# A change to a kernel

A Trainium2 kernel in Tile for eight cores. Each change is traced through the code before it is run; then its result is given, and at the end why.

## The inputs

From the reference program:

~~~python
D_MODEL = 1024
BATCH = 1
SEQ = 512
DEPTH = 1
D_MIX = D_MODEL
D_ATTN = D_MIX // 2
D_SSM = D_MIX - D_ATTN
ATTN_HEADS = 4
ATTN_QK_DIM = D_ATTN // (2 * ATTN_HEADS)
ATTN_V_DIM = D_ATTN // ATTN_HEADS
SSM_GROUP_WIDTH = 16
SSM_GROUPS = D_SSM // SSM_GROUP_WIDTH
SSM_STATE = 64
D_IN_PROJ = 3 * D_ATTN + D_SSM
N_EXPERTS = 32
TOP_K = 4
D_FF = D_MODEL
SWIGLU_LIMIT = 7.0
SWIGLU_ALPHA = 1.702
Q_BLOCK = 128
MOE_BLOCK = 128
RMS_EPS = 1e-6
DT_MIN = 1e-3
DT_MAX = 1e-1
MASK_VALUE = -1e30
kernel_name = 'hybrid_diffattn_s5_moe_block'
~~~

The reference program's inputs, by name, type and shape, before any split over the cores:

~~~text
x: bfloat16 [1, 512, 1024]
c: bfloat16 [1, 1024]
w_ada: bfloat16 [1, 1024, 6144]
b_ada: bfloat16 [1, 6144]
norm1_g: bfloat16 [1, 1024]
w_in: bfloat16 [1, 1024, 2048]
lq1: bfloat16 [1, 64]
lk1: bfloat16 [1, 64]
lq2: bfloat16 [1, 64]
lk2: bfloat16 [1, 64]
subln_g: bfloat16 [1, 128]
ssm_a_re: bfloat16 [1, 32, 64]
ssm_a_im: bfloat16 [1, 32, 64]
ssm_log_dt: bfloat16 [1, 32]
ssm_b_re: bfloat16 [1, 32, 64, 16]
ssm_b_im: bfloat16 [1, 32, 64, 16]
ssm_c_re: bfloat16 [1, 32, 16, 64]
ssm_c_im: bfloat16 [1, 32, 16, 64]
ssm_d: bfloat16 [1, 512]
w_glu: bfloat16 [1, 512, 512]
b_glu: bfloat16 [1, 512]
w_out: bfloat16 [1, 1024, 1024]
norm2_g: bfloat16 [1, 1024]
w_router: bfloat16 [1, 1024, 32]
b_router: bfloat16 [1, 32]
w1: bfloat16 [1, 32, 1024, 2048]
b1: bfloat16 [1, 32, 2048]
w2: bfloat16 [1, 32, 1024, 1024]
b2: bfloat16 [1, 32, 1024]
final_g: bfloat16 [1024]
~~~

## The kernel

This version passes the check below. Parts that the changes do not touch are left out, as marked.

~~~python
import math
import concourse.bass as bass
from concourse import mybir
A8 = ("core_a", "core_b", "hbm")
BF = mybir.dt.bfloat16
F32 = mybir.dt.float32
I32 = mybir.dt.int32
ACT = mybir.ActivationFunctionType
OP = mybir.AluOpType
AX = mybir.AxisListType
GROUPS = [list(range(8))]
NEG = -1.0e30
EPS = 1e-6
LAMBDA_INIT = 0.8 - 0.6 * math.exp(0.0)
def input_shard_spec():
    return {
        "w_ada": (None, None, A8),
        "b_ada": (None, A8),
        "ssm_a_re": (None, A8, None),
        "ssm_a_im": (None, A8, None),
        "ssm_log_dt": (None, A8),
        "ssm_b_re": (None, A8, None, None),
# ... lines 23 to 31 left out
def kernel(tc, ins, outs):
# ... lines 33 to 36 left out
    def sync_dep(later, earlier):
        tc.add_manual_dep(
            later.ins, earlier.ins.name,
            mybir.DependencyInfo(mybir.DependencyClass.Sync, mybir.DependencyReason.DATA),
            reason="pace loads",
        )
    vt, vs = nc.vector.tensor_tensor, nc.vector.tensor_scalar
    stt = nc.vector.scalar_tensor_tensor
    with (
        tc.sbuf_pool(name="ew", bufs=2) as ep,
        tc.sbuf_pool(name="keep", bufs=1) as kp,
    ):
        def psum_maker(pool, sizes):
            def make(dt=F32, tag="b"):
                if dt == F32:
                    return pool.tile([128, 512], F32, name="ps" + tag, tag=tag, bufs=sizes[tag])
                return pool.tile([128, 1024], BF, name="pb" + tag, tag=tag, bufs=sizes[tag])
            return make
        ident = kp.tile([128, 128], BF, name="ident")
        onesf = kp.tile([128, 128], F32, name="onesf")
        onesb = kp.tile([128, 128], BF, name="onesb")
        triu = kp.tile([128, 128], BF, name="triu")
        iotab = kp.tile([128, 128], BF, name="iotab")
        nhalf = kp.tile([128, 8], F32, name="nhalf")
        modT = kp.tile([128, 8, 6], F32, name="modT")
        vecs = kp.tile([128, 97], F32, name="vecs")
        x2h = kp.tile([128, 512], F32, name="x2h")
        g2h = kp.tile([128, 512], F32, name="g2h")
        fgh = kp.tile([128, 512], BF, name="fgh")
        b2x = kp.tile([68, 1024], BF, name="b2x")
        pre = kp.tile([128, 8, 512], BF, name="pre", tag="hall")
# ... lines 68 to 70 left out
        gR = kp.tile([128, 8, 4], F32, name="gR")
        def modvec(i):
            return modT[:].rearrange("p a b -> p (a b)")[:, i * 8:(i + 1) * 8]
        wt = {}
        def weight_in(e, pool):
            a = pool.tile([128, 8, 2048], BF, name="w1t", tag="w1t")
            wt[e, 0] = a
            src = ins["w1"][0, e].rearrange("(k p) f -> p k f", p=128)
            return [(a[:, 2 * c:2 * c + 2, :], src[:, 2 * c:2 * c + 2, :]) for c in range(4)]
        def weight_out(e, pool):
            b = pool.tile([128, 8, 1024], BF, name="w2t", tag="w2t")
            wt[e, 1] = b
            src = ins["w2"][0, e].rearrange("(k p) f -> p k f", p=128)
            return [(b[:, 4 * c:4 * c + 4, :], src[:, 4 * c:4 * c + 4, :]) for c in range(2)]
        def issue(chunks, after=None):
            for dst, src in chunks:
                d = nc.sync.dma_start(out=dst, in_=src)
                if after is not None:
                    sync_dep(d, after)
        ENG = mybir.EngineType
# ... lines 91 to 94 left out
        ):
            pst = psum_maker(ppa, {"a": 4, "b": 2, "c": 1, "y": 1})
            identf = ap.tile([128, 128], F32, name="identf")
            wrt = ap.tile([128, 8, 32], BF, name="wrt")
            brb = ap.tile([128, 32], BF, name="brb")
            brbc = ap.tile([128, 32], F32, name="brbc")
            qTr = ap.tile([128, 256], mybir.dt.float32r, name="qTr")
            kT = ap.tile([128, 512], mybir.dt.float32r, name="kT")
            uT = ap.tile([128, 512], BF, name="uT")
            vN = ap.tile([128, 4, 128], BF, name="vN")
            rx = ap.tile([128, 4], F32, name="rx")
            sp = ap.tile([128, 24, 2], F32, name="sp")
            dt_, are, rr, mag, phi, em, s1, c1, sh_, cm1, nr, ni, den, fr, fi, tA, tB, aim, tC, tD = [sp[:, i, :] for i in range(20)]
            cosT = ap.tile([128, 2, 512], BF, name="cosT")
            sinT = ap.tile([128, 2, 512], BF, name="sinT")
            bT = ap.tile([64, 512], BF, name="bT")
            cT = ap.tile([128, 3, 256], BF, name="cT")
            lamsl = ap.tile([128, 2], F32, name="lamsl")
            cbs = ap.tile([128, 768], BF, name="cbs")
            dsk = ap.tile([128, 1], F32, name="dsk")
            mrow = ap.tile([128, 2, 128], BF, name="mrow")
            g2s = ap.tile([128, 4], BF, name="g2s")
            azS = ap.tile([128, 8, 2, 128], BF, name="azS")
            PI = 3.1415925
            def rsq(out, in_, mean):
                vs(out=out, in0=in_, scalar1=mean, scalar2=EPS, op0=OP.mult, op1=OP.add)
                return nc.gpsimd.tensor_tensor(out=out, in0=out, in1=nhalf[:, 0:out.shape[-1]], op=OP.pow)
            with tc.sbuf_pool(name="p1", bufs=1) as p1:
                rowsC = p1.tile([8, 128], BF, name="rowsC")
                rowsA = p1.tile([6, 128], BF, name="rowsA")
                rowsB = p1.tile([14, 128], BF, name="rowsB", tag="rB")
                rows2 = p1.tile([70, 128], BF, name="rows2")
                ldt = p1.tile([2, 2], BF, name="ldt")
                wada = p1.tile([128, 8, 768], BF, name="wada", tag="wada")
                xs = p1.tile([128, 4, 1024], BF, name="xs", tag="xs")
                win = p1.tile([128, 8, 448], BF, name="win", tag="win")
                bn = p1.tile([128, 2, 2, 16], BF, name="bn")
                cn = p1.tile([128, 2, 64], BF, name="cn")
                lq = p1.tile([1, 4, 64], BF, name="lq")
                wsa = ins["w_ada"][0].rearrange("(k p) f -> p k f", p=128)
                wsrc = ins["w_in"][0].rearrange("(k p) f -> p k f", p=128)
                def load_x(c):
                    return nc.sync.dma_start(out=xs[:, 2 * c:2 * c + 2, :],
                                             in_=ins["x"][0, 256 * c:256 * c + 256].rearrange("(b p) f -> p b f", p=128))
# ... lines 139 to 144 left out
                dmy = p1.tile([128, 8], F32, name="dmy")
# ... lines 146 to 157 left out
                czt = p1.tile([128, 1024], BF, name="cz", tag="junk")
# ... lines 159 to 162 left out
                iotat = p1.tile([128, 512], F32, name="iotat")
                nc.gpsimd.iota(iotat[:], pattern=[[1, 512]], base=0, channel_multiplier=0,
                               allow_small_or_imprecise_dtypes=True)
                m2 = p1.tile([128, 2, 4], F32, name="m2")
# ... lines 167 to 178 left out
                cv = p1.tile([128, 8], F32, name="cv")
                chl = p1.tile([128, 8, 2], BF, name="chl")
                cth = p1.tile([128, 8], F32, name="cth")
# ... lines 182 to 186 left out
                mk = p1.tile([128, 4], F32, name="mk")
                pmk = p1.tile([128, 1], F32, name="pmk")
# ... lines 189 to 194 left out
                def gemv(g, ks):
                    for i in range(6):
                        for k in ks:
                            mi = nc.tensor.matmul(pm_[:, 6 * i + 2 * g:6 * i + 2 * g + 2], lhsT=wada[:, k, i * 128:(i + 1) * 128],
                                                  rhs=chl[:, k, :], start=(k == ks[0]), stop=(k == ks[-1]))
                    return mi
# ... lines 201 to 208 left out
                va = p1.tile([128, 6], F32, name="va")
# ... lines 210 to 217 left out
                phii = p1.tile([128, 2], I32, name="phii")
# ... lines 219 to 222 left out
                ca = p1.tile([128, 2], F32, name="ca")
                cai = p1.tile([128, 2], I32, name="cai")
# ... lines 225 to 234 left out
                vb = p1.tile([128, 14], F32, name="vb")
                ms_ = p1.tile([128, 6], F32, name="ms_")
# ... lines 237 to 244 left out
                slg = p1.tile([1, 128], BF, name="slg", tag="rB")
                late = []
                def load(out, in_):
                    late.append((out, in_))
# ... lines 249 to 265 left out
                wout = ep.tile([128, 8, 1024], BF, name="wout", tag="w2t")
# ... lines 267 to 271 left out
                load(out=brb[:], in_=ins["b_router"][0:1, :].to_broadcast([128, 32]))
                issue(late, msi)
                e0 = weight_in(0, ep) + weight_out(0, ep)
                issue([(fgh[:], ins["final_g"][bass.ds(hf * 512, 512)].rearrange("(o f) -> o f", o=1).to_broadcast([128, 512])),
                       (b2x[64:68, :], ins["b2"][0])])
                issue(e0[0:4])
                e1a = weight_in(1, ep)
                cys = {}
                def table(eng, j, off):
                    cy = p1.tile([128, 512], F32, name="cy", tag="cy", bufs=2)
                    cyi = p1.tile([128, 512], I32, name="cyi", tag="cyi", bufs=2)
                    eng.tensor_scalar(out=cy[:], in0=iotat[:], scalar1=phi[:, j:j + 1], scalar2=off, op0=OP.mult, op1=OP.add)
                    eng.tensor_copy(cyi[:], cy[:])
                    eng.tensor_tensor(out=cy[:], in0=cy[:], in1=cyi[:], op=OP.subtract)
                    cys[j, off] = cy
                def table_sin(j, off):
                    dst = cosT if off else sinT
                    nc.scalar.activation(dst[:, j, :], cys[j, off][:], ACT.Sin, scale=2 * PI)
                xT = p1.tile([128, 8, 512], BF, name="xT", tag="xT")
                a1 = p1.tile([128, 8], F32, name="a1")
                ssx = p1.tile([128, 4], F32, name="ssx")
                wmod = p1.tile([128, 8, 768], BF, name="wmod", tag="wada")
                whi, wlo, whu = wmod[:, :, 0:384], wmod[:, :, 384:640], wmod[:, :, 640:768]
                shl = p1.tile([128, 8, 2], BF, name="shl")
                pu = pst(tag="a")
                def square(b):
                    jk = p1.tile([128, 1024], BF, name="junk", tag="junk")
                    nc.scalar.activation(jk[:], xs[:, b, :], ACT.Square, accum_out=ssx[:, b:b + 1])
                def xpose(b):
                    pt = pst(BF)
                    for k in range(8):
                        nc.tensor.transpose(pt[:, k * 128:(k + 1) * 128], xs[:, b, k * 128:(k + 1) * 128], ident[:])
                    nc.vector.tensor_copy(xT[:, :, b * 128:(b + 1) * 128], pt[:].rearrange("p (k f) -> p k f", k=8))
                pwm = pst(tag="y")
                def warm(n, rhs=None):
                    for _ in range(n):
                        nc.tensor.matmul(pwm[:], lhsT=ident[:], rhs=onesb[:].unsqueeze(1).to_broadcast([128, 4, 128]) if rhs is None else rhs, start=True, stop=True)
# ... lines 309 to 324 left out
                bd = p1.tile([128, 4, 64], BF, name="bd")
# ... lines 326 to 354 left out
                shl2 = ap.tile([128, 8, 2], BF, name="shl2")
                nc.vector.tensor_copy(shl2[:, :, 0], modvec(3))
                vt(out=shl2[:, :, 1], in0=modvec(3), in1=shl2[:, :, 0], op=OP.subtract)
                rdg = p1.tile([128, 4, 128], F32, name="rdg", tag="rdg")
# ... lines 359 to 362 left out
                rbc = p1.tile([128, 512], F32, name="rbc")
# ... lines 364 to 370 left out
                def scale_hi(k):
                    nc.scalar.activation(whi[:, k, 0:256], win[:, k, 0:256], ACT.Copy, scale=a1[:, k:k + 1])
                def scale_lo(k):
                    stt(out=wlo[:, k, :], in0=win[:, k, 0:256], scalar=a1[:, k:k + 1], in1=whi[:, k, 0:256],
                        op0=OP.mult, op1=OP.subtract)
# ... lines 376 to 381 left out
                xq = p1.tile([128, 8, 256], BF, name="xq", tag="xq")
                nc.vector.tensor_copy(xq[:, :, 0:128], xT[:, :, bass.ds(hf * 128, 128)])
                nc.vector.tensor_copy(xq[:, :, 128:256], xT[:, :, bass.ds(384 - hf * 128, 128)])
                bt = p1.tile([128, 2, 2, 16], F32, name="bt")
# ... lines 386 to 396 left out
                qub = p1.tile([128, 2], F32, name="qub")
                uf = p1.tile([128, 512], F32, name="uf", tag="uf")
# ... lines 399 to 403 left out
                bu = [p1.tile([128, 2, 512], BF, name=f"bu{j}", tag="bu", bufs=2) for j in range(2)]
                pbu = {}
                def bu_mm(j, i, tag):
                    pbu[j, i] = pst(tag=tag)
                    nc.tensor.matmul(pbu[j, i][:], lhsT=bT[:, i * 256 + j * 128:i * 256 + (j + 1) * 128],
                                     rhs=uT[0:64, :], start=True, stop=True)
                def bu_copy(j, i):
                    nc.scalar.copy(bu[j][:, i, :], pbu[j, i][:])
                def kq(w, k, first, last):
                    nc.tensor.matmul(pk[:], lhsT=w[:, k, 128:256], rhs=xT[:, k, :], start=first, stop=last)
                    nc.tensor.matmul(pq[:, 0:256], lhsT=w[:, k, 0:128], rhs=xq[:, k, :], start=first, stop=last)
# ... lines 415 to 441 left out
                mma = p1.tile([128, 8, 512], BF, name="mma", tag="xs")
                mm = [mma[:, 0:4, :], mma[:, 4:8, :]]
                ww = [p1.tile([128, 2, 512], BF, name=f"ww{j}", tag="cyi", bufs=2) for j in range(2)]
                zz = [p1.tile([128, 2, 512], BF, name=f"zz{j}", tag=("junk", "rdg")[j]) for j in range(2)]
                def rotate(j, eng):
                    for o, (i, tab) in enumerate(((0, cosT), (1, sinT), (1, cosT), (0, sinT))):
                        eng.tensor_tensor(out=mm[j][:, o, :], in0=bu[j][:, i, :], in1=tab[:, j, :], op=OP.mult)
                        if o % 2:
                            eng.tensor_tensor(out=ww[j][:, o // 2, :], in0=mm[j][:, o - 1, :], in1=mm[j][:, o, :],
                                              op=OP.add if o == 1 else OP.subtract)
                def scan(j, i):
                    nc.vector.tensor_tensor_scan(out=zz[j][:, i, :], data0=mag[:, j:j + 1].to_broadcast([128, 512]),
                                                 data1=ww[j][:, i, :], initial=0.0, op0=OP.mult, op1=OP.add)
                PR = ((cosT, 0, 0), (sinT, 0, 2), (sinT, 1, 1), (cosT, 1, 2))
                def emit(j, i, eng):
                    tab, z, cm = PR[i]
                    pr = p1.tile([128, 512], BF, name="pr", tag="pr", bufs=4)
                    eng.tensor_tensor(out=pr[:], in0=zz[j][:, z, :], in1=tab[:, j, :], op=OP.mult)
                    return pr, cm
                def accum(j, i, prc):
                    nc.tensor.matmul(py[:], lhsT=cT[:, prc[1], j * 128:(j + 1) * 128], rhs=prc[0][:],
                                     start=(j == 0 and i == 0), stop=(j == 1 and i == 3))
# ... lines 464 to 468 left out
                vbc = p1.tile([128, 128], F32, name="vbc")
                nc.scalar.copy(vbc[:], pb[:, 128:256])
                cbd = p1.tile([128, 4, 128], BF, name="cbd")
# ... lines 472 to 476 left out
                lp = p1.tile([1, 2, 64], F32, name="lp", tag="lps")
                ls = p1.tile([1, 4], F32, name="ls")
# ... lines 479 to 482 left out
                qT = p1.tile([128, 512], F32, name="qT", tag="uf")
# ... lines 484 to 492 left out
                mbc = p1.tile([128, 3, 1024], F32, name="mbc", tag="wada")
                g1bc, s2bc, a2bc = mbc[:, 0, :], mbc[:, 1, :], mbc[:, 2, :]
                def rowcast_mm(i, half, tag="b"):
                    pr_ = pst(tag=tag)
                    for q in range(4):
                        r = i * 8 + half * 4 + q
                        sel = (ident[:, r:r + 1] if i < 5 else g2s[:, q:q + 1]).to_broadcast([128, 128])
                        for hl in range(2):
                            nc.tensor.matmul(pr_[:, q * 128:(q + 1) * 128], lhsT=sel, rhs=mrow[:, hl, :],
                                             start=(hl == 0), stop=(hl == 1))
                    return pr_
                def rowcast_out(i, half, dst, pr_):
                    sl = slice(half * 512, half * 512 + 512)
                    if i == 4:
                        nc.scalar.activation(dst[:, sl], pr_[:], ACT.Copy, bias=1.0)
                    else:
                        nc.scalar.copy(dst[:, sl], pr_[:])
                units = [(1, 4, 0), (1, 4, 1), (0, 2, 0), (0, 2, 1)]
                dn = {s: ap.tile([128, 8], F32, name=f"dn{s}") for s in range(2)}
                pes, pscs = {}, {}
                pea = p1.tile([128, 4, 512], BF, name="pea", tag="xq")
                def score(s, nk, m):
                    rs = slice(m * 64, m * 64 + 64)
                    psc = pst(tag="a")
                    nc.tensor.matmul(psc[:, 0:nk * 128], lhsT=qTr[rs, s * 128:(s + 1) * 128], rhs=kT[rs, 0:nk * 128],
                                     start=True, stop=False)
                    nc.tensor.matmul(psc[:, (nk - 2) * 128:nk * 128], lhsT=ident[:], rhs=cbs[:, s * 512:s * 512 + 256],
                                     start=False, stop=True)
                    pscs[s, m] = psc
                def warm_to(tile, n):
                    for _ in range(n):
                        nc.tensor.matmul(tile[:], lhsT=ident[:], rhs=onesb[:].unsqueeze(1).to_broadcast([128, 4, 128]),
                                         start=True, stop=True)
                def rowmax(s, nk, m):
                    d = dn[s]
                    nc.vector.tensor_reduce(out=d[:, m:m + 1], in_=pscs[s, m][:, 0:nk * 128], axis=AX.X, op=OP.max)
                    vs(out=d[:, 2 + m:3 + m], in0=d[:, m:m + 1], scalar1=-0.125, scalar2=None, op0=OP.mult)
                def expo(s, nk, m):
                    d = dn[s]
                    pe_ = pea[:, 2 * s + m, :]
                    nc.scalar.activation(pe_[:, 0:nk * 128], pscs[s, m][:, 0:nk * 128], ACT.Exp, scale=0.125,
                                         bias=d[:, 2 + m:3 + m], accum_out=d[:, 4 + m:5 + m])
                    pes[s, m] = pe_
                poss = {}
                def weigh(s, nk, m):
                    if m == 0:
                        poss[s] = pst(tag="a")
                    ptp = pst(BF)
                    pe_ = pes[s, m]
                    for kb in range(nk):
                        nc.tensor.transpose(ptp[:, kb * 128:(kb + 1) * 128], pe_[:, kb * 128:(kb + 1) * 128], ident[:])
                    pT = p1.tile([128, 512], BF, name="pT", tag="pT", bufs=2)
                    nc.scalar.copy(pT[:, 0:nk * 128], ptp[:, 0:nk * 128])
                    return pT
                def weigh_mm(s, nk, m, pT):
                    for kb in range(nk):
                        nc.tensor.matmul(poss[s][:, m * 128:(m + 1) * 128], lhsT=pT[:, kb * 128:(kb + 1) * 128],
                                         rhs=vN[:, kb, :], start=(kb == 0), stop=(kb == nk - 1))
# ... lines 551 to 569 left out
                slf = p1.tile([1, 128], F32, name="slf", tag="lps")
# ... lines 571 to 610 left out
                def combine(s):
                    d = dn[s]
                    po = poss[s]
                    o1 = ap.tile([128, 128], F32, name="o1", tag="o1", bufs=2)
                    nc.scalar.activation(o1[:], po[:, 128:256], ACT.Copy, scale=d[:, 7:8])
                    poss_of[id(o1)], dscale[id(o1)] = po[:, 0:128], d[:, 6:7]
                    oss = ap.tile([128, 4], F32, name="oss", tag="oss", bufs=2)
                    ojk = ap.tile([128, 128], BF, name="ojk", tag="ojk", bufs=2)
                    return o1, oss, ojk
                def combine_sq(o1, oss, ojk):
                    stt(out=o1[:], in0=poss_of[id(o1)], scalar=dscale[id(o1)], in1=o1[:], op0=OP.mult, op1=OP.subtract)
                    nc.scalar.activation(ojk[:], o1[:], ACT.Square, accum_out=oss[:, 0:1])
                def place_a(s, o1, oss, ojk):
                    on = ap.tile([128, 128], BF, name="on", tag="on", bufs=2)
                    vs(out=on[:], in0=o1[:], scalar1=oss[:, 2:3], scalar2=None, op0=OP.mult)
                    pto = pst(BF, tag="b")
                    nc.tensor.transpose(pto[:, 0:128], on[:], ident[:])
                    return pto
                def place_b(s, pto):
                    oT = ap.tile([128, 128], BF, name="oT", tag="oT", bufs=2)
                    vs(out=oT[:], in0=pto[:, 0:128], scalar1=lamsl[:, 1:2], scalar2=None, op0=OP.mult)
                    dst = azS[:, bass.ds(hf * 2, 2), 0, :] if s == 0 else azS[:, bass.ds(6 - hf * 2, 2), 0, :]
                    nc.vector.tensor_copy(dst, oT[:].unsqueeze(1).to_broadcast([128, 2, 128]))
                c1_ = combine(1)
                c0_ = combine(0)
                combine_sq(*c1_)
                combine_sq(*c0_)
                zS4 = azS[:, :, 1, :].rearrange("p (b h) f -> p b h f", h=2)
                yf = p1.tile([128, 512], F32, name="yf", tag="uf")
                yq = p1.tile([128, 512], F32, name="yq", tag="cy", bufs=2)
                HS = [slice(0, 256), slice(256, 512)]
                rsq(c1_[1][:, 2:3], c1_[1][:, 0:1], 1.0 / 128)
                for sl in HS:
                    stt(out=yf[:, sl], in0=uT[:, sl], scalar=dsk[:, 0:1], in1=py[:, sl], op0=OP.mult, op1=OP.add)
                    nc.scalar.activation(yq[:, sl], yf[:, sl], ACT.Square)
                rsq(c0_[1][:, 2:3], c0_[1][:, 0:1], 1.0 / 128)
                def yq_poly(sl):
                    vs(out=yq[:, sl], in0=yq[:, sl], scalar1=0.044715, scalar2=1.0, op0=OP.mult, op1=OP.add)
                    vt(out=yq[:, sl], in0=yq[:, sl], in1=yf[:, sl], op=OP.mult)
                    nc.scalar.activation(yq[:, sl], yq[:, sl], ACT.Tanh, scale=math.sqrt(2.0 / math.pi))
                def zout(i):
                    sl = HS[i]
                    for h in range(2):
                        stt(out=zS4[:, 2 * i:2 * i + 2, h, :], in0=yq[:, sl].rearrange("p (b f) -> p b f", b=2), scalar=1.0,
                            in1=yf[:, sl].rearrange("p (b f) -> p b f", b=2), op0=OP.add, op1=OP.mult)
                yq_poly(HS[0])
                pwm = pst(tag="b")
                warm_to(pwm, 5)
                pto1 = place_a(1, *c1_)
                warm_to(pwm, 2)
                yq_poly(HS[1])
                pto0 = place_a(0, *c0_)
                place_b(1, pto1)
                zout(0)
                place_b(0, pto0)
                zout(1)
                rowcast_out(4, 0, a2bc, ra0)
                rowcast_out(4, 1, a2bc, ra1)
                rg0 = rowcast_mm(2, 0, "c")
                rg1 = rowcast_mm(2, 1)
                psw = pst(tag="y")
                for k in range(8):
                    for hl in range(2):
                        nc.tensor.matmul(psw[:, 0:32], lhsT=shl2[:, k, hl:hl + 1].to_broadcast([128, 128]), rhs=wrt[:, k, :],
                                         start=(k == 0 and hl == 0), stop=(k == 7 and hl == 1))
                rowcast_out(2, 0, g1bc, rg0)
                rowcast_out(2, 1, g1bc, rg1)
                rs0 = rowcast_mm(3, 0)
                rowcast_out(3, 0, s2bc, rs0)
                rs1 = rowcast_mm(3, 1, "c")
                rowcast_out(3, 1, s2bc, rs1)
                rf0 = rowcast_mm(5, 0)
                rowcast_out(5, 0, g2h, rf0)
                vt(out=brbc[:], in0=psw[:, 0:32], in1=brb[:], op=OP.add)
                pwm = pst(tag="y")
                warm_to(pwm, 8)
                for h in range(2):
                    nc.gpsimd.tensor_tensor(out=a2bc[:, h * 512:h * 512 + 512], in0=a2bc[:, h * 512:h * 512 + 512],
                                            in1=n2bc[:, h * 512:h * 512 + 512], op=OP.mult)
                azw = p1.tile([128, 8, 448], BF, name="azR", tag="win")
                azR = azw[:].rearrange("p a b -> p (a b)")[:, 0:2048].rearrange("p (r t f) -> p r t f", r=8, t=2)
                with tc.collective(replica_groups=GROUPS, shared_outs=[azR], sems=1) as cc:
                    inc = cc.remote_dma_broadcast_einops(azR.rearrange("p r t f -> p r (t f)"),
                                                         azS[:].rearrange("p r t f -> p r (t f)"), remote_sem=cc.sems[0],
                                                         rearrange="R p S f -> S p R f")
                    cc.wait_inc(cc.sems[0], inc, acquire=[azR])
                azi = nc.gpsimd.memset(dmy[:, 0:1], 0.0)
                issue(e0[4:6] + e1a[0:1], azi)
                acb = p1.tile([128, 8, 512], BF, name="acb", tag="xs")
                acf = acb.rearrange("p a b -> p (a b)")
                atc, zc, zh, so = [acf[:, i * 512:(i + 1) * 512].rearrange("p (a b) -> p a b", a=4) for i in range(4)]
                hb, tgf, hs = acf[:, 2048:3072], acf[:, 3072:3584], acf[:, 3584:4096]
                tg = tgf.rearrange("p (a b) -> p a b", a=4)
                bgh = ap.tile([128, 4], F32, name="bgh")
                vs(out=bgh[:], in0=vecs[:, 28:32], scalar1=0.5, scalar2=None, op0=OP.mult)
                azR4 = azR.rearrange("p (b h) t f -> p b h t f", h=2)
                vt(out=zc, in0=azR4[:, :, 0, 1, :], in1=azR4[:, :, 1, 1, :], op=OP.add)
                zhi = vs(out=zh, in0=zc, scalar1=0.25, scalar2=None, op0=OP.mult)
                vt(out=atc, in0=azR4[:, :, 0, 0, :], in1=azR4[:, :, 1, 0, :], op=OP.add)
                pmx = [pst(tag="a"), pst(tag="a")]
                for t in range(4):
                    pg = pst(tag="c" if t % 2 else "y")
                    for k in range(4):
                        nc.tensor.matmul(pg[:, 0:128], lhsT=wglu[:, k, t * 128:(t + 1) * 128], rhs=zc[:, k, :],
                                         start=(k == 0), stop=(k == 3))
                    nc.scalar.activation(tg[:, t, :], pg[:, 0:128], ACT.Tanh, scale=0.25, bias=bgh[:, t:t + 1])
                    stt(out=so[:, t, :], in0=tg[:, t, :], scalar=1.0, in1=zh[:, t, :], op0=OP.add, op1=OP.mult)
                for n in range(2):
                    for k in range(4):
                        nc.tensor.matmul(pmx[n][:], lhsT=atc[:, k, :], rhs=wout[:, k, n * 512:(n + 1) * 512],
                                         start=(k == 0), stop=False)
                for n in range(2):
                    for k in range(4):
                        nc.tensor.matmul(pmx[n][:], lhsT=so[:, k, :], rhs=wout[:, 4 + k, n * 512:(n + 1) * 512],
                                         start=False, stop=(k == 3))
                x2t = p1.tile([128, 2048], F32, name="x2t", tag="xT")
                x2, hTf = x2t[:, 0:1024], x2t[:, 1024:2048]
                s2 = ap.tile([128, 4], F32, name="s2")
                hbr = hb
                pth = [pst(BF), pst(BF)]
                hT = p1.tile([128, 2, 512], BF, name="hT", tag="junk")
                plg = pst(tag="c")
                pwm = pst(tag="y")
                lg = ap.tile([128, 32], F32, name="lg")
                SLS = [slice(0, 512), slice(512, 1024)]
                for n in range(2):
                    vt(out=x2[:, SLS[n]], in0=pmx[n][:], in1=g1bc[:, SLS[n]], op=OP.mult)
                    vt(out=x2[:, SLS[n]], in0=x2[:, SLS[n]], in1=xb[:, SLS[n]], op=OP.add)
                    if n == 0:
                        nc.scalar.activation(hTf[:, SLS[0]], x2[:, SLS[0]], ACT.Square, accum_out=s2[:, 0:1])
                    (nc.gpsimd, nc.vector)[n].tensor_tensor(out=a2bc[:, SLS[n]], in0=x2[:, SLS[n]], in1=a2bc[:, SLS[n]], op=OP.mult)
                    nc.scalar.copy(hbr[:, SLS[n]], a2bc[:, SLS[n]])
                    warm_to(pwm, 2 if n else 8)
                    for k in range(4):
                        nc.tensor.transpose(pth[n][:, k * 128:(k + 1) * 128], hbr[:, n * 512 + k * 128:n * 512 + (k + 1) * 128], ident[:])
                stt(out=hTf[:, SLS[1]], in0=x2[:, SLS[1]], scalar=1.0, in1=x2[:, SLS[1]], op0=OP.mult, op1=OP.mult,
                    accum_out=s2[:, 1:2])
                vt(out=s2[:, 2:3], in0=s2[:, 0:1], in1=s2[:, 1:2], op=OP.add)
                rsq(s2[:, 3:4], s2[:, 2:3], 1.0 / 1024)
                for n in range(2):
                    (nc.vector.tensor_copy, nc.scalar.copy)[n](hT[:, n, :], pth[n][:, 0:512])
                    for k in range(4 * n, 4 * n + 4):
                        nc.tensor.matmul(plg[:, 0:32], lhsT=hT[:, k // 4, (k % 4) * 128:(k % 4 + 1) * 128], rhs=wrt[:, k, :],
                                         start=(k == 0), stop=(k == 7))
                warm_to(pwm, 12)
                stt(out=lg[:], in0=plg[:, 0:32], scalar=s2[:, 3:4], in1=brbc[:], op0=OP.mult, op1=OP.add)
                m8 = ap.tile([128, 8], F32, name="m8")
                nm = ap.tile([128, 4], F32, name="nm")
                nc.vector.max(out=m8[:], in_=lg[:])
                vs(out=nm[:, 0:1], in0=m8[:, 0:1], scalar1=-1.0, scalar2=None, op0=OP.mult)
                eg = ap.tile([128, 32], F32, name="eg")
                gt = ap.tile([128, 32], F32, name="gt")
                nc.scalar.activation(eg[:], lg[:], ACT.Exp, bias=nm[:, 0:1])
                stt(out=hs, in0=a2bc[:, bass.ds(hf * 512, 512)], scalar=s2[:, 3:4], in1=s2bc[:, bass.ds(hf * 512, 512)],
                    op0=OP.mult, op1=OP.add)
                stt(out=gt[:], in0=lg[:], scalar=m8[:, 3:4], in1=eg[:], op0=OP.is_ge, op1=OP.mult, accum_out=nm[:, 1:2])
                nc.vector.reciprocal(nm[:, 2:3], nm[:, 1:2])
                vs(out=gt[:], in0=gt[:], scalar1=nm[:, 2:3], scalar2=None, op0=OP.mult)
                hall = kp.tile([128, 8, 512], BF, name="hall", tag="hall")
                with tc.collective(replica_groups=GROUPS, shared_outs=[gR[:], hall[:]], sems=2) as cc:
                    inc1 = cc.remote_dma_broadcast_einops(gR[:], gt[:].rearrange("p (s f) -> p s f", s=8), remote_sem=cc.sems[1],
                                                          rearrange="R p S f -> S p R f")
                    inc0 = cc.remote_dma_broadcast_einops(hall[:], hs, remote_sem=cc.sems[0], repeat="R p f -> S p R f")
                    cc.wait_inc(cc.sems[0], inc0, acquire=[hall[:]])
                    cc.wait_inc(cc.sems[1], inc1, acquire=[gR[:]])
                hi_ = nc.gpsimd.memset(dmy[:, 0:1], 0.0)
                issue(e1a[1:4], hi_)
                vs(out=b2x[64:68, :], in0=b2x[64:68, :], scalar1=2.0, scalar2=None, op0=OP.mult)
                nc.vector.tensor_copy(x2h[:], x2[:, bass.ds(hf * 512, 512)])
        with (
            tc.sbuf_pool(name="mo", bufs=1, reuse_waits="tile") as mp,
            tc.psum_pool(name="psm", bufs=4, reuse_waits="tile") as ppm,
        ):
            pst = psum_maker(ppm, {"a": 4, "b": 3, "c": 1})
            G = mp.tile([128, 4, 4], F32, name="G")
            Gh = mp.tile([128, 16], F32, name="Gh")
            Mb = mp.tile([128, 5, 4], BF, name="Mb")
            gi = nc.vector.tensor_copy(G[:], gR[:].rearrange("p (b h) f -> p b h f", h=2)[:, :, 0, :])
            vs(out=Mb[:, 0:4, :], in0=G[:], scalar1=0.0, scalar2=None, op0=OP.is_gt)
            n_cap = 24
            vs(out=Gh[:], in0=G[:].rearrange("p a b -> p (a b)"), scalar1=0.5, scalar2=None, op0=OP.mult)
            ppos = pst()
            for b in range(4):
                for b_ in range(b):
                    nc.tensor.matmul(ppos[:, 4 * b:4 * b + 4], lhsT=onesb[:], rhs=Mb[:, b_, :], start=(b_ == 0), stop=False)
                nc.tensor.matmul(ppos[:, 4 * b:4 * b + 4], lhsT=triu[:], rhs=Mb[:, b, :], start=(b == 0), stop=True)
            pcn = pst()
            for b in range(4):
                nc.tensor.matmul(pcn[:, 0:4], lhsT=onesb[:], rhs=Mb[:, b, :], start=(b == 0), stop=(b == 3))
            posm = mp.tile([128, 4, 4], F32, name="posm")
            pmf = posm[:].rearrange("p a b -> p (a b)")
            stt(out=pmf, in0=ppos[:, 0:16], scalar=1.0, in1=Mb[:, 0:4, :].rearrange("p a b -> p (a b)"), op0=OP.add, op1=OP.mult)
            vs(out=pmf, in0=pmf, scalar1=-1.0, scalar2=None, op0=OP.add)
            cf = mp.tile([128, 4], F32, name="cf")
            nb = mp.tile([128, 4], F32, name="nb")
            nbi = mp.tile([128, 4], I32, name="nbi")
            cum = mp.tile([128, 4], F32, name="cum")
            ovf = mp.tile([128, 24], F32, name="ovf")
            ovs = mp.tile([128, 24], F32, name="ovs")
            ovt = mp.tile([128, 24], F32, name="ovt")
            ovi = mp.tile([1, 32], I32, name="ovi")
            iof = mp.tile([128, 24], F32, name="iof")
            nc.gpsimd.iota(iof[:], pattern=[[1, 24]], base=0, channel_multiplier=0, allow_small_or_imprecise_dtypes=True)
            vs(out=cf[:], in0=pcn[:, 0:4], scalar1=-128.0, scalar2=0.0, op0=OP.add, op1=OP.max)
            vs(out=cf[:], in0=cf[:], scalar1=31.5, scalar2=1.0 / 64, op0=OP.add, op1=OP.mult)
            nc.vector.tensor_copy(nbi[:], cf[:])
            nc.vector.tensor_copy(nb[:], nbi[:])
            nc.vector.tensor_copy(cum[:, 0:1], nb[:, 0:1])
            for t in range(1, 4):
                vt(out=cum[:, t:t + 1], in0=cum[:, t - 1:t], in1=nb[:, t:t + 1], op=OP.add)
            nc.vector.memset(ovf[:], 0.0)
            vs(out=ovs[:], in0=iof[:], scalar1=64.0, scalar2=128.0, op0=OP.mult, op1=OP.add)
            vs(out=nb[:], in0=nb[:], scalar1=-64.0, scalar2=None, op0=OP.mult)
            for t in range(4):
                vs(out=ovt[:], in0=iof[:], scalar1=cum[:, t:t + 1], scalar2=None, op0=OP.is_ge)
                vt(out=ovf[:], in0=ovf[:], in1=ovt[:], op=OP.add)
                stt(out=ovs[:], in0=ovt[:], scalar=nb[:, t:t + 1], in1=ovs[:], op0=OP.mult, op1=OP.add)
            nc.vector.memset(ovi[:], 0)
            vs(out=ovi[0:1, 0:24], in0=ovf[0:1, :], scalar1=3.0, scalar2=None, op0=OP.min)
            nc.vector.tensor_copy(ovi[0:1, 25:26], cum[0:1, 3:4])
            b1u = mp.tile([128, 4, 16], F32, name="b1u")
            b1g = mp.tile([128, 4, 16], F32, name="b1g")
            nc.gpsimd.tensor_copy(b1g[:].rearrange("p a b -> p (a b)"), vecs[:, 33:97])
            nc.gpsimd.tensor_scalar(out=b1u[:].rearrange("p a b -> p (a b)"), in0=vecs[:, 33:97], scalar1=1.0, scalar2=None, op0=OP.add)
            PT = [mp.tile([128, 512], BF, name=f"PT{e}") for e in range(4)]
            CW = ((0, 320), (320, 192))
            rsX = [mp.tile([128, 8, w], BF, name=f"rsX{c}") for c, (_, w) in enumerate(CW)]
            def combine(c, b, terms, done):
                o, w = CW[c]
                for n in ((0,), (1,)) if c == 0 else ((0, 1),):
                    pc = pst(tag="a")
                    for i, (pt_, y_, K) in enumerate(terms):
                        nc.tensor.matmul(pc[:, 0:w * len(n)], lhsT=pt_[0:K, b * 128:(b + 1) * 128],
                                         rhs=y_[0:K, :].rearrange("p (n f) -> p n f", n=2)[:, n[0]:n[-1] + 1, o:o + w],
                                         start=(i == 0), stop=(i == len(terms) - 1))
                    done(c, slice(2 * b + n[0], 2 * b + n[-1] + 1), pc[:, 0:w * len(n)])
            for c in range(2):
                nc.gpsimd.memset(rsX[c][:], 0.0)
            ys = [mp.tile([128, 1024], BF, name=f"ys{e}") for e in range(4)]
            idf = mp.tile([128, 64], F32, name="idf")
            nc.vector.tensor_copy(idf[:], ident[:, 0:64])
            def dispatch(pcol, gcol, PTe, N, M=None, rows=False):
                oh = mp.tile([128, 4, 128], BF, name="oh", tag="oh", bufs=2)
                og = mp.tile([128, 4, 128], BF, name="og", tag="og", bufs=2)
                xg = mp.tile([128, 8, 128], BF, name="xg", tag="xg", bufs=2)
                for b in range(4):
                    vs(out=oh[:, b, 0:N], in0=iotab[:, 0:N], scalar1=pcol(b), scalar2=None, op0=OP.is_equal)
                for half in range(2):
                    px = pst()
                    if rows:
                        for b in range(4):
                            nc.tensor.matmul(px[0:N, :], lhsT=oh[:, b, 0:N], rhs=hall[:, 2 * b + half, :],
                                             start=(b == 0), stop=(b == 3))
                        xr = mp.tile([128, 512], BF, name="xr", tag="tt", bufs=2)
                        nc.scalar.copy(xr[0:N, :], px[0:N, :])
                        pxt = pst(BF)
                        for q in range(4):
                            nc.tensor.transpose(pxt[:, q * N:(q + 1) * N], xr[0:N, q * 128:(q + 1) * 128], ident[0:N, 0:N])
                        nc.scalar.copy(xg[:, half * 4:half * 4 + 4, 0:N], pxt[:, 0:4 * N].rearrange("p (a b) -> p a b", a=4))
                        continue
                    for q in range(4):
                        for b in range(4):
                            nc.tensor.matmul(px[:, q * N:(q + 1) * N],
                                             lhsT=hall[:, 2 * b + half, q * 128:(q + 1) * 128], rhs=oh[:, b, 0:N],
                                             start=(b == 0), stop=(b == 3))
                    nc.scalar.copy(xg[:, half * 4:half * 4 + 4, 0:N], px[:, 0:4 * N].rearrange("p (a b) -> p a b", a=4))
                for b in range(4):
                    vs(out=og[:, b, 0:N], in0=oh[:, b, 0:N], scalar1=gcol(b), scalar2=None, op0=OP.mult)
                M = M or N
                if M > N:
                    nc.vector.tensor_copy(og[:, :, N:M], GhV)
                ptt = pst(BF)
                for b in range(4):
                    nc.tensor.transpose(ptt[0:M, b * 128:(b + 1) * 128], og[:, b, 0:M], ident[:])
                nc.scalar.copy(PTe[0:M, :], ptt[0:M, 0:512])
                return xg
            def hidden(xg, w1e, bg, bu_, N, rows=False):
                hte = mp.tile([128, 8, 128], BF, name="hte", tag="hte", bufs=2)
                for half in range(2):
                    pga, pup = pst(tag="a"), pst(tag="a")
                    if rows:
                        for z, pz in enumerate((pga, pup)):
                            pr_ = pst()
                            for k in range(8):
                                nc.tensor.matmul(pr_[0:N, :], lhsT=xg[:, k, 0:N],
                                                 rhs=w1e[:, k, z * 1024 + half * 512:z * 1024 + half * 512 + 512],
                                                 start=(k == 0), stop=(k == 7))
                            sr = mp.tile([128, 512], F32, name="sr", tag="ga", bufs=2)
                            nc.vector.tensor_copy(sr[0:N, :], pr_[0:N, :])
                            for q in range(4):
                                nc.tensor.transpose(pz[:, q * N:(q + 1) * N], sr[0:N, q * 128:(q + 1) * 128], idf[0:N, 0:N])
                    for q in range(0 if rows else 4):
                        f = half * 4 + q
                        for k in range(8):
                            nc.tensor.matmul(pga[:, q * N:(q + 1) * N], lhsT=w1e[:, k, f * 128:(f + 1) * 128],
                                             rhs=xg[:, k, 0:N], start=(k == 0), stop=(k == 7))
                        for k in range(8):
                            nc.tensor.matmul(pup[:, q * N:(q + 1) * N], lhsT=w1e[:, k, 1024 + f * 128:1024 + (f + 1) * 128],
                                             rhs=xg[:, k, 0:N], start=(k == 0), stop=(k == 7))
                    ga = mp.tile([128, 512], F32, name="ga", tag="ga", bufs=2)
                    up = mp.tile([128, 512], BF, name="up", tag="up", bufs=2)
                    tt = mp.tile([128, 512], BF, name="tt", tag="tt", bufs=2)
                    for q in range(4):
                        f = half * 4 + q
                        sl = slice(q * N, q * N + N)
                        vs(out=ga[:, sl], in0=pga[:, sl], scalar1=bg(f), scalar2=7.0, op0=OP.add, op1=OP.min)
                        vs(out=up[:, sl], in0=pup[:, sl], scalar1=bu_(f), scalar2=8.0, op0=OP.add, op1=OP.min)
                    nc.scalar.activation(tt[:, 0:4 * N], ga[:, 0:4 * N], ACT.Tanh, scale=0.851)
                    stt(out=ga[:, 0:4 * N], in0=tt[:, 0:4 * N], scalar=1.0, in1=ga[:, 0:4 * N], op0=OP.add, op1=OP.mult)
                    stt(out=hte[:, half * 4:half * 4 + 4, 0:N], in0=up[:, 0:4 * N].rearrange("p (a b) -> p a b", a=4), scalar=-6.0,
                        in1=ga[:, 0:4 * N].rearrange("p (a b) -> p a b", a=4), op0=OP.max, op1=OP.mult)
                return hte
            def output(hte, w2e, yse, N):
                for n in range(2):
                    py_ = pst()
                    for f in range(8):
                        nc.tensor.matmul(py_[0:N, :], lhsT=hte[:, f, 0:N], rhs=w2e[:, f, n * 512:(n + 1) * 512],
                                         start=(f == 0), stop=(f == 7))
                    if n == 0:
                        nc.vector.tensor_copy(yse[0:N, n * 512:(n + 1) * 512], py_[0:N, :])
                    else:
                        nc.scalar.copy(yse[0:N, n * 512:(n + 1) * 512], py_[0:N, :])
            GhV = Gh[:].rearrange("p (b e) -> p b e", e=4)
            SPE, DVE = mybir.EngineType.SP, mybir.EngineType.DVE
            def over_in(i, er, PTo, M=None):
                pm1 = mp.tile([128, 4], F32, name="pm1", tag="pm1")
                gm1 = mp.tile([128, 4], F32, name="gm1", tag="gm1")
                bgo = mp.tile([128, 16], F32, name="bgo", tag="bgo")
                buo = mp.tile([128, 16], F32, name="buo", tag="buo")
                sto = mp.tile([128, 1], F32, name="sto", tag="sto")
                nc.vector.tensor_copy(sto[:], ovs[:, 0:1] if i is None else ovs[:, bass.ds(i, 1)])
                nc.vector.tensor_copy(pm1[:].unsqueeze(2), posm[:, :, bass.ds(er, 1)])
                vs(out=pm1[:], in0=pm1[:], scalar1=sto[:, 0:1], scalar2=None, op0=OP.subtract)
                nc.vector.tensor_copy(gm1[:].unsqueeze(2), GhV[:, :, bass.ds(er, 1)])
                nc.vector.tensor_copy(bgo[:].unsqueeze(1), b1g[:, bass.ds(er, 1), :])
                nc.vector.tensor_copy(buo[:].unsqueeze(1), b1u[:, bass.ds(er, 1), :])
                xgo = dispatch(lambda b: pm1[:, b:b + 1], lambda b: gm1[:, b:b + 1], PTo, 64, M, rows=i is not None)
                return xgo, bgo, buo
            def load_over(ereg, w1o, w2o):
                nc.sync.dma_start(out=w1o[:], in_=ins["w1"][0, bass.ds(ereg, 1)].rearrange("o (k p) f -> p (o k) f", p=128))
                nc.sync.dma_start(out=w2o[:], in_=ins["w2"][0, bass.ds(ereg, 1)].rearrange("o (k p) f -> p (o k) f", p=128))
            with tc.sbuf_pool(name="ep3", bufs=1, reuse_waits="tile") as ep3:
                xg0 = dispatch(lambda b: posm[:, b, 0:1], lambda b: GhV[:, b, 0:1], PT[0], 128)
                issue(weight_out(1, ep), gi)
                w1x = ep3.tile([128, 8, 2048], BF, name="w1t", tag="w1t")
                w2x = ep3.tile([128, 8, 1024], BF, name="w2t", tag="w2t")
                n_over = nc.values_load(ovi[0:1, 25:26], min_val=0, max_val=24)
                with tc.For_i(1, n_over, 1) as it:
                    er = nc.values_load(ovi[0:1, bass.ds(it, 1)], min_val=0, max_val=3)
                    PTx = mp.tile([128, 512], BF, name="PTx", tag="PT4")
                    yx = mp.tile([128, 1024], BF, name="yx", tag="ys4")
                    load_over(er, w1x, w2x)
                    xgx, bgo, buo = over_in(it, er, PTx)
                    htx = hidden(xgx, w1x, lambda f: bgo[:, f:f + 1], lambda f: buo[:, 8 + f:9 + f], 64, rows=True)
                    output(htx, w2x, yx, 64)
                    def add_over(c, sl, pc):
                        rx_ = rsX[c][:, sl, :].rearrange("p a b -> p (a b)")
                        vt(out=rx_, in0=pc, in1=rx_, op=OP.add)
                    for c in range(2):
                        for b in range(4):
                            combine(c, b, [(PTx, yx, 64)], add_over)
                issue(weight_in(2, ep3) + weight_out(2, ep3), gi)
                e_first = nc.values_load(ovi[0:1, 0:1], min_val=0, max_val=3, engines=[SPE, DVE])
                PT.append(mp.tile([128, 512], BF, name="PT4", tag="PT4"))
                ys.append(mp.tile([128, 1024], BF, name="ys4", tag="ys4"))
                nc.gpsimd.tensor_copy(ys[4][64:68, :], b2x[64:68, :])
                units = []
                units.append((xg0, lambda f: b1g[:, 0, f:f + 1], lambda f: b1u[:, 0, 8 + f:9 + f]))
                for e in range(5):
                    N = 128 if e < 4 else 64
                    if e == 3:
                        issue(weight_in(3, ep) + weight_out(3, ep))
                    if e == 4:
                        wt[4, 0] = ep.tile([128, 8, 2048], BF, name="w1t", tag="w1t")
                        wt[4, 1] = ep.tile([128, 8, 1024], BF, name="w2t", tag="w2t")
                        load_over(e_first, wt[4, 0], wt[4, 1])
                    xg_, bg_, bu__ = units[e]
                    hte_ = hidden(xg_, wt[e, 0], bg_, bu__, N)
                    if e > 0:
                        output(*prev)
                    if e < 3:
                        x = dispatch(lambda b: posm[:, b, e + 1:e + 2], lambda b: GhV[:, b, e + 1:e + 2], PT[e + 1], 128)
                        units.append((x, (lambda f, e=e: b1g[:, e + 1, f:f + 1]), (lambda f, e=e: b1u[:, e + 1, 8 + f:9 + f])))
                    elif e == 3:
                        x, bgo, buo = over_in(None, e_first, PT[4], 68)
                        units.append((x, (lambda f: bgo[:, f:f + 1]), (lambda f: buo[:, 8 + f:9 + f])))
                    prev = (hte_, wt[e, 1], ys[e], N)
                output(*prev)
            with tc.sbuf_pool(name="tl", bufs=1, reuse_waits="tile") as tp:
                rsS = [tp.tile([128, 8, w], BF, name=f"rsS{c}") for c, (_, w) in enumerate(CW)]
                rsR = [tp.tile([128, 8, w], BF, name=f"rsR{c}") for c, (_, w) in enumerate(CW)]
                def add_all(c, sl, pc):
                    vt(out=rsS[c][:, sl, :].rearrange("p a b -> p (a b)"), in0=pc,
                       in1=rsX[c][:, sl, :].rearrange("p a b -> p (a b)"), op=OP.add)
                for c in range(2):
                    for b in range(4):
                        combine(c, b, [(PT[e], ys[e], 128 if e < 4 else 68) for e in range(5)], add_all)
                x3 = tp.tile([128, 512], F32, name="x3")
                ssq = tp.tile([128, 4], F32, name="ssq")
                jk2 = tp.tile([128, 512], BF, name="jk2")
                fs = [tp.tile([128, w + 2 * c], BF, name=f"fs{c}") for c, (_, w) in enumerate(CW)]
                fR = [tp.tile([128, 8, w + 2 * c], BF, name=f"fR{c}") for c, (_, w) in enumerate(CW)]
                with tc.collective(replica_groups=GROUPS, shared_outs=[rsR[0][:], rsR[1][:]], sems=2) as cc:
                    inc = [cc.remote_dma_broadcast_einops(rsR[c][:], rsS[c][:], remote_sem=cc.sems[c],
                                                          rearrange="R p S f -> S p R f") for c in range(2)]
                    for c in range(2):
                        cc.wait_inc(cc.sems[c], inc[c], acquire=[rsR[c][:]])
                for c, (o, w) in enumerate(CW):
                    sl = slice(o, o + w)
                    pf = pst()
                    for r in range(8):
                        nc.tensor.matmul(pf[:, 0:w], lhsT=ident[:], rhs=rsR[c][:, r, :], start=(r == 0), stop=(r == 7))
                    vt(out=x3[:, sl], in0=pf[:, 0:w], in1=g2h[:, sl], op=OP.mult)
                    vt(out=x3[:, sl], in0=x3[:, sl], in1=x2h[:, sl], op=OP.add)
                    nc.scalar.activation(jk2[:, sl], x3[:, sl], ACT.Square, accum_out=ssq[:, c:c + 1])
                    vt(out=fs[c][:, 0:w], in0=x3[:, sl], in1=fgh[:, sl], op=OP.mult)
                rt = tp.tile([128, 4], F32, name="rt")
                nc.scalar.activation(rt[:, 0:1], ssq[:, 1:2], ACT.Sqrt)
                vt(out=ssq[:, 2:3], in0=ssq[:, 0:1], in1=ssq[:, 1:2], op=OP.add)
                nc.vector.tensor_copy(fs[1][:, 192:193], ssq[:, 2:3])
                vt(out=fs[1][:, 193:194], in0=ssq[:, 2:3], in1=fs[1][:, 192:193], op=OP.subtract)
                with tc.collective(replica_groups=GROUPS, shared_outs=[fR[0][:], fR[1][:]], sems=2) as cc:
                    inc = [cc.remote_dma_broadcast_einops(fR[c][:], fs[c][:], remote_sem=cc.sems[c], repeat="R p f -> S p R f")
                           for c in range(2)]
                    for c in range(2):
                        cc.wait_inc(cc.sems[c], inc[c], acquire=[fR[c][:]])
                sf = tp.tile([128, 3, 4], F32, name="sf")
                fR4 = [fR[c][:].rearrange("p (b h) f -> p b h f", h=2) for c in range(2)]
                nc.vector.tensor_reduce(out=sf[:, 0, :], in_=fR4[1][:, :, :, 192:194], axis=AX.XY, op=OP.add)
                vs(out=sf[:, 1, :], in0=sf[:, 0, :], scalar1=1.0 / 1024, scalar2=EPS, op0=OP.mult, op1=OP.add)
                nc.scalar.activation(rt[:], sf[:, 1, :], ACT.Sqrt)
                nc.vector.reciprocal(sf[:, 2, :], rt[:])
                of = tp.tile([128, 4, 2, 512], BF, name="of")
                ov = outs[0][0].rearrange("(b p) f -> p b f", p=128)
                def scaled(eng, b, c):
                    o, w = CW[c]
                    if eng is nc.vector:
                        vs(out=of[:, b, :, o:o + w], in0=fR4[c][:, b, :, 0:w], scalar1=sf[:, 2, b:b + 1], scalar2=None, op0=OP.mult)
                    else:
                        nc.scalar.activation(of[:, b, :, o:o + w], fR4[c][:, b, :, 0:w], ACT.Copy, scale=sf[:, 2, b:b + 1])
# ... lines 1051 to 1058 left out
~~~

## The check

Each version is built for the chip and then run in the instruction-level simulator with its race detector on. The run must end, and the outputs must be finite and agree with the reference within bounds. A version can fail by a data race, a semaphore race, a deadlock, NaN or inf, wrong values, a read of memory that it has not written, or a refusal by the build. The simulator fills memory that was never written with NaN and refuses most reads of bytes that still belong to an earlier tile. Tile gives a tile its slot at its first write; tiles of one tag take their slots in the order in which the code first writes them, while other ready work may be reordered; a deadlock over slots is found when the kernel is built. The race detector takes semaphore waits and drains, with what follows from them, as order. Queue order serves between TensorE's matmuls and transposes, except in the row-tile case below; on another engine it does not order a compute instruction's write after an earlier compute instruction's read, whatever the distance. It also counts as data races, when nothing orders them, two engines on one PSUM bank and 32-partition quadrant, reads included; two matmuls from different row tiles of one tiling mode into one bank and quadrant; and two Pool instructions in which different Q7 cores both read or both write the same 16 partitions, the cores being counted from each operand's start partition. A wait on an engine's compute instruction covers its earlier compute instructions. Most reads of SBUF or PSUM bytes last written under another tensor's name are refused, padding included.

## Change 1, to the kernel above

~~~diff
--- before.py
+++ after.py
@@ -695,7 +695,7 @@
                                                          rearrange="R p S f -> S p R f")
                     cc.wait_inc(cc.sems[0], inc, acquire=[azR])
                 azi = nc.gpsimd.memset(dmy[:, 0:1], 0.0)
-                issue(e0[4:6] + e1a[0:1], azi)
+                issue(e0[4:6] + e1a[0:2], azi)
                 acb = p1.tile([128, 8, 512], BF, name="acb", tag="xs")
                 acf = acb.rearrange("p a b -> p (a b)")
                 atc, zc, zh, so = [acf[:, i * 512:(i + 1) * 512].rearrange("p (a b) -> p a b", a=4) for i in range(4)]
@@ -774,7 +774,7 @@
                     cc.wait_inc(cc.sems[0], inc0, acquire=[hall[:]])
                     cc.wait_inc(cc.sems[1], inc1, acquire=[gR[:]])
                 hi_ = nc.gpsimd.memset(dmy[:, 0:1], 0.0)
-                issue(e1a[1:4], hi_)
+                issue(e1a[2:3], hi_)
                 vs(out=b2x[64:68, :], in0=b2x[64:68, :], scalar1=2.0, scalar2=None, op0=OP.mult)
                 nc.vector.tensor_copy(x2h[:], x2[:, bass.ds(hf * 512, 512)])
         with (
@@ -951,7 +951,6 @@
                 nc.sync.dma_start(out=w2o[:], in_=ins["w2"][0, bass.ds(ereg, 1)].rearrange("o (k p) f -> p (o k) f", p=128))
             with tc.sbuf_pool(name="ep3", bufs=1, reuse_waits="tile") as ep3:
                 xg0 = dispatch(lambda b: posm[:, b, 0:1], lambda b: GhV[:, b, 0:1], PT[0], 128)
-                issue(weight_out(1, ep), gi)
                 w1x = ep3.tile([128, 8, 2048], BF, name="w1t", tag="w1t")
                 w2x = ep3.tile([128, 8, 1024], BF, name="w2t", tag="w2t")
                 n_over = nc.values_load(ovi[0:1, 25:26], min_val=0, max_val=24)
@@ -969,6 +968,7 @@
                     for c in range(2):
                         for b in range(4):
                             combine(c, b, [(PTx, yx, 64)], add_over)
+                issue(e1a[3:4] + weight_out(1, ep), gi)
                 issue(weight_in(2, ep3) + weight_out(2, ep3), gi)
                 e_first = nc.values_load(ovi[0:1, 0:1], min_val=0, max_val=3, engines=[SPE, DVE])
                 PT.append(mp.tile([128, 512], BF, name="PT4", tag="PT4"))
~~~

### Trace

1. Hunks in order.
   - Hunk 1: after `azi`, SP issues `e0[4:6] + e1a[0:2]` instead of `e1a[0:1]`. This touches pool `ep`, tag `w1t`, expert 1's tile, k rows 2..3.
   - Hunk 2: after `hi_`, SP issues `e1a[2:3]` instead of `e1a[1:4]`.
   - Hunk 3: `issue(weight_out(1, ep), gi)` before the overflow loop is removed (pool `ep`, tag `w2t`, entry `wt[1, 1]`).
   - Hunk 4: after the loop, `issue(e1a[3:4] + weight_out(1, ep), gi)` is added.

2. Are all chunks of expert 1 still written once? `weight_in` returns `for c in range(4)`, each chunk covering `a[:, 2 * c:2 * c + 2, :]`. The slices [0:2], [2:3] and [3:4] give c = 0,1 then 2 then 3, so k rows are 0..3, 4..5 and 6..7. That makes eight rows, no gap and no overlap. For w2, `range(2)` gives rows 0..3 and 4..7, both issued by hunk 4. `e0` has 4 + 2 entries, issued as [0:4] and [4:6], unchanged. Coverage is complete.

3. Does chunk 1, now issued earlier, land on live bytes? `e1a` is the second `w1t` tile of `ep`, which has `bufs=2`; expert 0 holds the other slot. No earlier tile held this slot under the tag. Its first write is still chunk 0 after `azi`, so slot order is unchanged. Chunk 1 writes rows 2..3 of the same tile, and its first reader is `hidden` at e=1. Nothing else in the printed code names those bytes in between.

4. Can the new place of chunk 3 come after a reader? Readers of `wt[1, 0]` sit in `hte_ = hidden(xg_, wt[e, 0], bg_, bu__, N)`. The first trip, e=0, reads `wt[0, 0]`. At e=1, k = 6 and 7 read `w1e[:, 6..7, ...]`, written by chunk 3, which is issued in the code before `for e in range(5)`. Tile records that write before the read and makes TensorE wait for the DMA. The loop body uses `w1x` and `w2x` only, which are `ep3` tiles, so no trip of `For_i` needs chunk 3, with zero trips or many.

5. Does `wt[1, 1]` exist before use, and does its slot come free? The dict entry is set when hunk 4 evaluates `weight_out(1, ep)`. The first use is `prev = (hte_, wt[e, 1], ys[e], N)` at e=1, with `output(*prev)` at e=2. Tag `w2t` of `ep` is first written in this order: `wout`, expert 0, expert 1, expert 3, expert 4, over two slots. Expert 1 takes `wout`'s slot. The last `wout` reads are the `pmx` matmuls, before the `hall` collective and the loop, so release does not depend on anything after hunk 4. Expert 3 then takes expert 0's slot, whose last read, `output` for expert 0, is emitted at e=1, before `e == 3`. Expert 4 takes expert 1's slot, last read at e=2. Removing the earlier call does not change this order.

6. Could the later issue close a wait cycle over `ep3`? The next line, `issue(weight_in(2, ep3) + weight_out(2, ep3), gi)`, reuses the `w1x` and `w2x` slots, released by the loop's last readers. Hunk 4's DMAs stand ahead of it on SP and wait for `gi` and, for w2, for `wout`'s release. `gi` is a VectorE copy of `gR` before the loop, needing the finished collective. Neither wait depends on a later SP DMA. No cycle forms.

7. Does the edge across the loop break semaphore counting? `sync_dep(d, gi)` now joins an instruction after the loop to one before it. The unchanged weight_in(2) line forms the same kind of edge, and the loop's back edge and the waits around it are generated by Tile. The dependency of chunk 3 on `gi` is about pacing, since its real data order is in step 4. Chunks 0 to 2 can be in flight on entering the loop, and nothing in the loop touches them. Their completion is still tracked for the e=1 reader.

8. Are the operands and the queue legal? Every moved DMA is a plain bf16 HBM-to-SBUF copy from `nc.sync` with 128 partitions outermost; the Trainium skill's DMA page assigns plain loads to HWDGE and says that queue order does not order data, only completion semaphores do. The chunks write disjoint rows, so none needs order against another. No shape, PSUM bank, collective semaphore or pool size changes.

9. Weighing: the riskiest new access is the `hidden` read of k rows 6..7 at e=1, closed by chunk 3 being issued in `issue(e1a[3:4] + weight_out(1, ep), gi)` before the expert loop. The change moves prefetch bytes out of the loop's way, with the same tiles and tag order. The forecast is a pass; a remaining doubt is only how Tile schedules around the loop.

Verdict before the run: it passes the check (chance of passing: 94 in 100).

### Result

The version passed the check.

## Why change 1 passed

A near version read memory that it had not written, or went out of bounds:

~~~text
concourse.bass_interp.WorkerFailure: Worker process crashed during simulation: 1 (exit code 1), 2 (exit code 1), 3 (exit code 1), 4 (exit code 1), 5 (exit code 1), 6 (exit code 1), 7 (exit code 1), 8 (exit code 1)
Worker 1 raised RuntimeError: Attempt to read data for sbuf tensor w1t_336 (id: 70) accessed memory that's uninitialized
(The other workers' errors are in this exception's `raised`, and on stderr.)
~~~

From that version to this one:

~~~diff
--- before.py
+++ after.py
@@ -952,5 +952,4 @@
             with tc.sbuf_pool(name="ep3", bufs=1, reuse_waits="tile") as ep3:
                 xg0 = dispatch(lambda b: posm[:, b, 0:1], lambda b: GhV[:, b, 0:1], PT[0], 128)
-                issue(weight_out(1, ep), gi)
                 w1x = ep3.tile([128, 8, 2048], BF, name="w1t", tag="w1t")
                 w2x = ep3.tile([128, 8, 1024], BF, name="w2t", tag="w2t")
@@ -970,4 +969,5 @@
                         for b in range(4):
                             combine(c, b, [(PTx, yx, 64)], add_over)
+                issue(e1a[3:4] + weight_out(1, ep), gi)
                 issue(weight_in(2, ep3) + weight_out(2, ep3), gi)
                 e_first = nc.values_load(ovi[0:1, 0:1], min_val=0, max_val=3, engines=[SPE, DVE])
~~~

The change splits expert 1's first weight into three issues, so the easy break is a lost chunk. `weight_in` only builds four (destination, source) pairs; nothing is loaded until `issue` is given them. The version sends `e1a[0:2]` after `azi`, `e1a[2:3]` after `hi_` and the last quarter in `issue(e1a[3:4] + weight_out(1, ep), gi)`, so k rows 0..3, 4..5 and 6..7 are each written once. That last line stands in the code before `for e in range(5)`, where `hidden` at e=1 reads `wt[1, 0]` for all eight k. Tile therefore makes the read wait for the DMA.

The near version has the same first two slices but no `e1a[3:4]` anywhere. Rows 6..7 of the tile are then allocated and never loaded, and its run stops with uninitialized memory in `w1t_336`. The message gives neither expert nor rows. The diff does: the added `e1a[3:4]` is its only new write to a `w1t` tile, the moved `weight_out` fills `w2t`, and with it the run passes, so the unwritten bytes were rows 6..7 of expert 1. The rule is the checker's: a matmul's read of bytes that were never written is refused.

The later place is harmless to the loop, which of the expert weights reads only `w1x` and `w2x`. `gi` is issued before the loop and needs nothing from it.

On a chip. No chip run of this version is shown, and a pass in the simulator leaves that open.

The trace in hindsight. The forecast was right. Step 2 decided it by recounting the slices: c = 0,1, then 2, then 3. Step 4 tied rows 6..7 to their first reader at e=1, and step 9 named that same access as the riskiest, and the near version lacked the write for exactly that read. The recount of step 5 holds too: `wout`, experts 0, 1, 3 and 4 share two `w2t` slots, and expert 0's last read is emitted at e=1. The pass settles, for the simulator, step 7's doubt about the edge across the loop and step 6's question of a wait cycle. Step 3's claim about earlier users of the slot rests on the printed lines only.

To carry over. When a list of prefetch chunks is split over several `issue` calls, add up the slices to see that they cover the whole list, and check that the last one stands in the code before the first read of its rows.
